# A change to a kernel

A Trainium2 kernel in raw Bass. Each change is traced through the code before it is run; then its result is given, and at the end why.

## The inputs

From the reference program:

~~~python
D_MODEL = 1024
BATCH = 1
SEQ = 256
DEPTH = 2
CONV_WIDTH = 512
CONV_HEADS = 8
CONV_HEAD_DIM = CONV_WIDTH // CONV_HEADS
CONV_K = 3
GMLP_WIDTH = 512
GMLP_HEADS = 4
GMLP_HEAD_DIM = GMLP_WIDTH // GMLP_HEADS
CHUNK = 128
MIX_WIDTH = CONV_WIDTH + GMLP_WIDTH
IN_PROJ_WIDTH = 3 * CONV_WIDTH + 2 * GMLP_WIDTH
D_FF_DENSE = 2816
N_EXPERTS = 8
TOP_K = 2
D_FF_EXPERT = 3584
N_DENSE = (DEPTH + 1) // 2
N_MOE = DEPTH // 2
ALPHA = (2 * DEPTH) ** 0.25
BETA = (8 * DEPTH) ** -0.25
LN_EPS = 1e-5
RMS_EPS = 1e-6
kernel_name = "hybrid_conv_sgu_moe_deepnorm"
_drawn_inputs = setup_inputs
def setup_inputs(seed: int = 0) -> dict:
    key = jax.random.key(seed)
    ks = jax.random.split(key, 24)
    n = jax.random.normal
    f32 = jnp.float32
    return {
        "x": n(ks[0], (BATCH, SEQ, D_MODEL), f32),
        "w_in": n(ks[1], (DEPTH, D_MODEL, IN_PROJ_WIDTH), f32) * D_MODEL ** -0.5,
        "conv_w": n(ks[2], (DEPTH, CONV_K, CONV_WIDTH), f32) * CONV_K ** -0.5,
        "v_g": 1.0 + 0.01 * n(ks[3], (DEPTH, GMLP_WIDTH), f32),
        "v_b": 0.01 * n(ks[4], (DEPTH, GMLP_WIDTH), f32),
        "w_s": n(ks[5], (DEPTH, GMLP_HEADS, CHUNK, CHUNK), f32) * CHUNK ** -0.5,
        "b_s": 1.0 + 0.01 * n(ks[6], (DEPTH, GMLP_HEADS, CHUNK), f32),
        "out_g": 1.0 + 0.01 * n(ks[7], (DEPTH, MIX_WIDTH), f32),
        "w_out": n(ks[8], (DEPTH, MIX_WIDTH, D_MODEL), f32) * (BETA * MIX_WIDTH ** -0.5),
        "ln1_g": 1.0 + 0.01 * n(ks[9], (DEPTH, D_MODEL), f32),
        "ln1_b": 0.01 * n(ks[10], (DEPTH, D_MODEL), f32),
        "ln2_g": 1.0 + 0.01 * n(ks[11], (DEPTH, D_MODEL), f32),
        "ln2_b": 0.01 * n(ks[12], (DEPTH, D_MODEL), f32),
        "w_gate": n(ks[13], (N_DENSE, D_MODEL, D_FF_DENSE), f32) * D_MODEL ** -0.5,
        "w_up": n(ks[14], (N_DENSE, D_MODEL, D_FF_DENSE), f32) * D_MODEL ** -0.5,
        "w_down": n(ks[15], (N_DENSE, D_FF_DENSE, D_MODEL), f32) * (BETA * D_FF_DENSE ** -0.5),
        "w_router": n(ks[16], (N_MOE, D_MODEL, N_EXPERTS), f32) * D_MODEL ** -0.5,
        "we_gate": n(ks[17], (N_MOE, N_EXPERTS, D_MODEL, D_FF_EXPERT), f32) * D_MODEL ** -0.5,
        "we_up": n(ks[18], (N_MOE, N_EXPERTS, D_MODEL, D_FF_EXPERT), f32) * D_MODEL ** -0.5,
        "we_down": n(ks[19], (N_MOE, N_EXPERTS, D_FF_EXPERT, D_MODEL), f32) * (BETA * D_FF_EXPERT ** -0.5),
    }
def setup_inputs(seed=0):
    import zlib
    import numpy as np
    out = dict(_drawn_inputs(seed))
    spreads = {}
    factors = {'v_g': 8.0,
     'v_b': 8.0,
     'b_s': 8.0,
     'out_g': 8.0,
     'ln1_g': 3.076,
     'ln1_b': 2.963,
     'ln2_g': 3.458,
     'ln2_b': 3.134}
    for name, (base, spread) in spreads.items():
        noise = np.random.default_rng([zlib.crc32(name.encode()), seed]).standard_normal(out[name].shape)
        drawn = base * np.exp(spread * noise) if base else spread * noise
        out[name] = __import__('jax').numpy.asarray(drawn.astype(out[name].dtype))
    for name, factor in factors.items():
        out[name] = (out[name] * factor).astype(out[name].dtype)
    return out
~~~

## The kernel

This version passes the check below. Parts that the changes do not touch are left out, as marked.

~~~python
import concourse.bass as bass
from concourse import mybir
from contextlib import ExitStack
P = 128
BANK = 512
DEPTH = 2
ALPHA = (2 * DEPTH) ** 0.25
LN_EPS = 1e-5
RMS_EPS = 1e-6
TOP_K = 2
def hybrid_trunk_kernel(nc, x_in, w_in, conv_w, v_g, v_b, w_s, b_s, out_g, w_out, ln1_g, ln1_b, ln2_g, ln2_b,
                        w_gate, w_up, w_down, w_router, we_gate, we_up, we_down, out):
    f32 = mybir.dt.float32
    f32r = mybir.dt.float32r
    i32 = mybir.dt.int32
# ... lines 16 to 19 left out
    _, TOK, D = x_in.shape
    NT = TOK // P
    KD = D // P
    CW = conv_w.shape[2]
    TAPS = conv_w.shape[1]
    CB = CW // P
    GW = v_g.shape[1]
    HEADS = w_s.shape[1]
    E = we_gate.shape[1]
    FF_D = w_gate.shape[2]
    FF_E = we_gate.shape[3]
    CONV_HD = 64
    PIECE = 2048
    RING = 6
    PARTS = 4
    HALF = 2 * P
    COL = 512
    MIX = 2 * 5 + 4
    GROUPS = FF_D // HALF
    STEPS = FF_E // COL
    N_STEPS = E * STEPS
    E_PIECES = 6 * STEPS
    MOE_PIECES = 6 * N_STEPS
    DENSE_AT = MIX
# ... lines 44 to 49 stand in the diff
        return dense_gate(j) + 1
    def dense_down(j):
        return dense_gate(j + 1) + 2 if j < GROUPS - 1 else MIX1_AT - 1
    def step_at(i):
        return MOE_AT + (6 * i - 2 if i else 0)
    def step_down(i):
        return step_at(i + 1) + 4 if i < N_STEPS - 1 else MOE_AT + MOE_PIECES - 2
    ctx = ExitStack()
    with ctx:
        def sb(name, shape, dt=f32):
            return ctx.enter_context(nc.sbuf_tensor(name, shape, dt))
        def sem(name):
            return ctx.enter_context(nc.semaphore(name))
        raw = sb("raw", [P, RING, PIECE])
        w_hi = sb("w_hi", [P, PARTS, PIECE], f32r)
        w_lo = sb("w_lo", [P, PARTS, PIECE], f32r)
# ... lines 66 to 73 left out
        ident = sb("ident", [P, P])
        mean_conv = sb("mean_conv", [P, P])
        mean_gmlp = sb("mean_gmlp", [P, P])
        before = sb("before", [P, P])
        ones = sb("ones", [P, P])
        N_CHAN = DEPTH * (TAPS * CB + KD)
        chan_rows = sb("chan_rows", [N_CHAN, P])
        chan = sb("chan", [P, N_CHAN])
        wr = sb("wr", [P, KD, E])
# ... lines 83 to 91 stand in the diff
            work = early("work", [P, 4112])
            v_rows = early("v_rows", [P, 2, GW])
            bs_rows = early("bs_rows", [P, DEPTH, HEADS, P])
            wsT = early("wsT", [P, DEPTH * HEADS, P])
        hT_hi = sb("hT_hi", [P, COL], f32r)
        hT_lo = sb("hT_lo", [P, COL], f32r)
# ... lines 98 to 109 left out
        ws_raw = y_work[:, 0:1024].rearrange("p (l s) -> p l s", s=P)
# ... lines 111 to 113 left out
        h_e = y_work[:, 1024:2048].rearrange("p (i f) -> p i f", i=2)
        xT = work[:, 0:2048].rearrange("p (k t) -> p k t", k=KD)
        xT_hi, xT_lo, y_hi, y_lo = (
            a[:, :].rearrange("p (k t) -> p k t", k=KD) for a in (t_hi, t_lo, a_hi, a_lo))
        x_hi, x_lo = (a[:, :].rearrange("p (n d) -> p n d", n=NT) for a in (t_hi, t_lo))
        xg_hi, xg_lo = (a[:, :].rearrange("p (i k t) -> p i k t", i=2, k=KD) for a in (a_hi, a_lo))
        h_hi, h_lo = (a[:, 0:4 * TOK].rearrange("p (i b t) -> p i b t", i=2, b=2) for a in (a_hi, a_lo))
        stats = small[:, 0:12]
# ... lines 122 to 127 stand in the diff
        tmp_e = small[:, 80:96].rearrange("p (n e) -> p n e", n=NT)
        rest = small[:, 96:112].rearrange("p (n e) -> p n e", n=NT)
        combine = small[:, 112:128].rearrange("p (n e) -> p n e", n=NT)
        mask = small[:, 128:144].rearrange("p (n e) -> p n e", n=NT)
# ... lines 132 to 140 left out
        most = small[:, 180:181]
# ... lines 142 to 147 left out
        accp = ctx.enter_context(nc.psum_tensor("accp", [P, 4, BANK], f32))
        turn = ctx.enter_context(nc.psum_tensor("turn", [P, 4, BANK], f32))
# ... lines 150 to 162 stand in the diff
        ident_zero, ident_ready, consts_ready, before_ones, ws_masked, mean_conv_ready = (
            sem(n) for n in ("ident_zero", "ident_ready", "consts_ready", "before_ones", "ws_masked",
                             "mean_conv_ready"))
        x_transposed, ws_transposed, chan_transposed = sem("x_transposed"), sem("ws_transposed"), sem("chan_transposed")
        wsT_ready, chan_ready, xT_hi_ready, xT_ready = (
            sem(n) for n in ("wsT_ready", "chan_ready", "xT_hi_ready", "xT_ready"))
        z_done, v_gelu, v_var, v_rstd, v_ready, cg_ready, q_ready, zb_ready, y_conv_raw = (
            sem(n) for n in ("z_done", "v_gelu", "v_var", "v_rstd", "v_ready", "cg_ready", "q_ready", "zb_ready",
                             "y_conv_raw"))
        u_gelu, y_gmlp_raw, conv_squared, gmlp_squared = (
            sem(n) for n in ("u_gelu", "y_gmlp_raw", "conv_squared", "gmlp_squared"))
        conv_mean, gmlp_mean, rms_log, rms_ready, y_normed, y_hi_ready, y_ready = (
# ... lines 175 to 177 left out
        logits_done, gap_ready, gap_exp, mask_ready, pos_done, counts_ready, pick_ready, x_hi_ready, x_lo_ready = (
            sem(n) for n in ("logits_done", "gap_ready", "gap_exp", "mask_ready", "pos_done", "counts_ready",
                             "pick_ready", "x_hi_ready", "x_lo_ready"))
        gathered, xg_hi_ready, xg_lo_ready, xg_piece, xg_copied = (
            sem(n) for n in ("gathered", "xg_hi_ready", "xg_lo_ready", "xg_piece", "xg_copied"))
        slots_written, slots_read = sem("slots_written"), sem("slots_read")
        e_silu, e_h, e_hT, e_hT_hi, e_hT_lo, ys_hi_ready, ys_ready, scattered, acc_added = (
            sem(n) for n in ("e_silu", "e_h", "e_hT", "e_hT_hi", "e_hT_lo", "ys_hi_ready", "ys_ready", "scattered",
                             "acc_added"))
        over_loaded, over_hi, over_split, over_used, over_pick, over_gathered, over_xg = (
            sem(n) for n in ("over_loaded", "over_hi", "over_split", "over_used", "over_pick", "over_gathered",
                             "over_xg"))
        over_silu, over_h, over_hT, over_hT_hi, over_hT_lo, over_ys_hi, over_ys, over_scattered, over_added = (
            sem(n) for n in ("over_silu", "over_h", "over_hT", "over_hT_hi", "over_hT_lo", "over_ys_hi", "over_ys",
                             "over_scattered", "over_added"))
        out_scaled, out0_ready, out1_ready = sem("out_scaled"), sem("out0_ready"), sem("out1_ready")
# ... lines 194 to 199 stand in the diff
            return NT + 4 * e + j
        def over_piece(e, j):
            return e * E_PIECES + (j + 1)
        SCATTER = [(n, half) for n in range(NT) for half in range(2)]
        block = ctx.enter_context(nc.Block())
        @block.sync
# ... lines 206 to 212 stand in the diff
                return w[:, c0:c0 + HALF].rearrange("(k p) f -> p k f", p=P)
            def rows(w, r0):
                return w[r0:r0 + HALF, :].rearrange("(j p) d -> p j d", p=P)
# ... lines 216 to 239 stand in the diff
                load(dense_up(j), columns(w_up[0], j * HALF))
                if j:
                    load(dense_down(j - 1), rows(w_down[0], (j - 1) * HALF))
            load(dense_down(GROUPS - 1), rows(w_down[0], (GROUPS - 1) * HALF))
# ... lines 244 to 258 left out
            for n, half, ready, count in ((0, 1, out1_ready, 1), (0, 0, out0_ready, 1), (1, 0, out1_ready, 2),
                                          (1, 1, out1_ready, 3)):
                cols = slice(half * BANK, (half + 1) * BANK)
                sp.wait_ge(ready, count)
                sp.dma_start(out[0, n * P:(n + 1) * P, cols], x[:, n, cols]).then_inc(out_written, 16)
            sp.wait_ge(out_written, 16 * 2 * NT)
        @block.gpsimd
        def _(pool):
            nc.gpsimd.memset(ident[:], 0.0).then_inc(ident_zero, 1)
# ... lines 268 to 275 stand in the diff
            nc.gpsimd.iota(slot_iota[:], pattern=[[1, TOK]], base=0, channel_multiplier=0,
                           allow_small_or_imprecise_dtypes=True)
# ... lines 278 to 282 left out
            pool.wait_ge(ws_loaded, 16)
            nc.gpsimd.affine_select(out=ws_raw, in_=ws_raw, compare_op=ALU.is_ge, fill=0.0, base=0,
# ... lines 285 to 291 stand in the diff
                    power(ln_var, ln_rstd, 2 + n, NT * number + n + 1)
                pool.wait_ge(ln_norm, transposed(number, 1, 1))
                for i, a in enumerate(following):
# ... lines 295 to 317 left out
        def _(act):
            r0 = 0
            for src in (conv_w.rearrange("l k (c p) -> (l k c) p", p=P),
                        out_g.rearrange("l (c p) -> (l c) p", p=P)):
                n = src.shape[0]
# ... lines 323 to 329 stand in the diff
            def splits(first, last):
                for p in range(first, last + 1):
                    split_hi(p)
            def used(p):
                act.wait_ge(piece_used, upto(p))
            def round_xT(build, n, half, source):
                nc.scalar.copy(xT_hi[:, 4 * half:4 * half + 4, n * P:(n + 1) * P], source).then_inc(xT_hi_ready, 1)
            def round_tile(build, n):
# ... lines 338 to 350 stand in the diff
                    used(at + 2 + i)
                    nc.scalar.copy(cg[:, 2 * i:2 * i + 2, :],
                                   turn_half[:, 4 + 2 * i:6 + 2 * i, :]).then_inc(cg_ready, 1)
                    split_hi(at + 6 + i)
# ... lines 355 to 359 left out
                splits(at + 11, at + 12)
                def roots(group, mean_sem, means, buf):
# ... lines 362 to 368 stand in the diff
                                             scale=-0.5).then_inc(rms_ready, 1)
                def round_y(group, i):
                    act.wait_ge(y_normed, 4 * l + 2 * group + i + 1)
                    c = CB * group + 2 * i
                    nc.scalar.copy(y_hi[:, c:c + 2, :], y[:, c:c + 2, :]).then_inc(y_hi_ready, 1)
# ... lines 374 to 392 left out
                if l == 0:
                    round_tile(1, 0)
                    splits(DENSE_AT + 2, DENSE_AT + 3)
                    round_tile(1, 1)
                    for j in range(GROUPS):
# ... lines 398 to 407 stand in the diff
                                h_hi_ready, 1)
# ... lines 409 to 416 stand in the diff
            for n in range(NT):
                for half in range(2):
                    act.wait_ge(x_transposed, transposed(3, n, half))
                    nc.scalar.copy(xT[:, 4 * half:4 * half + 4, n * P:(n + 1) * P],
                                   turn[:, 2 * n + half, :].rearrange("p (k t) -> p k t", t=P)).then_inc(rows_copied, 1)
                act.wait_ge(ln_norm, transposed(2, n, 1))
                nc.scalar.copy(x_hi[:, n, :], x[:, n, :]).then_inc(x_hi_ready, 1)
                split_hi(MOE_AT + 2 + n)
            act.wait_ge(gap_ready, 1)
            nc.scalar.activation(exp_gap, gap, ACT.Exp).then_inc(gap_exp, 1)
# ... lines 427 to 439 stand in the diff
            def copy_pick(e):
                act.wait_ge(slots_written, e + 1)
                nc.scalar.copy(pickT[:], accp[:, 3, 0:TOK]).then_inc(slots_read, 1)
            def copy_tokens(e, j):
                act.wait_ge(xg_piece, 4 * (e - 1) + j + 1)
                half = slice(4 * (j % 2), 4 * (j % 2) + 4)
                part = xg_lo if j // 2 else xg_hi
                nc.scalar.copy(part[:, e % 2, half, :], misc_half).then_inc(xg_copied, 1)
# ... lines 448 to 459 left out
            for i in range(N_STEPS):
# ... lines 461 to 469 left out
                else:
                    split_hi(b + 4)
                    for n in range(NT):
                        act.wait_ge(x_lo_ready, NT)
# ... lines 474 to 480 stand in the diff
                    if j >= 2:
                        act.wait_ge(over_split, over_piece(e, j - 2))
                    act.dma_start(raw[:, j % 2, :].rearrange("p (k f) -> p k f", k=src.shape[1]),
                                  src).then_inc(over_loaded, 16)
                def round_piece(j):
                    act.wait_ge(over_loaded, e * (16 * E_PIECES) + 16 * (j + 1))
                    if j >= PARTS:
                        act.wait_ge(over_used, over_piece(e, j - PARTS))
# ... lines 489 to 496 stand in the diff
                        for half in range(2):
                            load(6 * s + 2 * i + half,
# ... lines 499 to 501 left out
                    nc.scalar.activation(silu_e[:, 0, :], turn[:, 0, :], ACT.Silu).then_inc(over_silu, 1)
                    act.wait_ge(over_hT, e * STEPS + (s + 1))
                    nc.scalar.copy(hT_hi[:], accp[:, 2, :]).then_inc(over_hT_hi, 1)
                    for half in range(2):
                        load(6 * s + 4 + half, wd[:, 4 * s + 2 * half:4 * s + 2 * half + 2, :])
                        round_piece(6 * s + 4 + half)
                act.wait_ge(over_used, over_piece(e, E_PIECES - 1))
# ... lines 509 to 515 stand in the diff
        @block.vector
        def _(dve):
# ... lines 518 to 521 left out
                dve.wait_ge(dve_step, steps[0])
# ... lines 523 to 529 stand in the diff
                    split_lo(p)
            def used(p):
                dve.wait_ge(piece_used, upto(p))
            def rest_of_xT(build, n, half, source):
                dve.wait_ge(xT_hi_ready, transposed(build, n, half))
                at = slice(n * P, (n + 1) * P)
                rest_of(xT_lo[:, 4 * half:4 * half + 4, at], source,
                        xT_hi[:, 4 * half:4 * half + 4, at]).then_inc(xT_ready, 1)
            def rest_of_tile(build, n):
                for half in range(2):
                    rest_of_xT(build, n, half, turn[:, 2 * n + half, :].rearrange("p (k t) -> p k t", t=P))
# ... lines 541 to 548 left out
            def layer_norm(number, last_piece):
                def sums(n, half):
# ... lines 551 to 556 left out
                    cols = slice(half * BANK, (half + 1) * BANK)
# ... lines 558 to 560 left out
                def normalise(n):
                    variance(n, 2 + n, 2, LN_EPS, ln_var)
                    for half in range(2):
                        cols = slice(half * BANK, (half + 1) * BANK)
# ... lines 565 to 569 left out
                    for half in range(2):
                        cols = slice(half * BANK, (half + 1) * BANK)
# ... lines 572 to 574 left out
                build = number + 1
# ... lines 576 to 592 left out
            for h in range(P // CONV_HD):
# ... lines 594 to 602 stand in the diff
                dve.wait_ge(vrows_reloaded if l else vrows_loaded, 32)
                for n in range(NT):
                    dve.wait_ge(v_gelu, NT * l + n + 1)
                    statistics(v[:, n, :], n, n, GW, LN_EPS, v_var)
# ... lines 607 to 643 left out
                def over_rms(group, buf):
                    c0 = CB * group
# ... lines 646 to 681 left out
                if l == 0:
                    splits(DENSE_AT + 2, DENSE_AT + 3)
                    for j in range(GROUPS):
                        p = DENSE_AT + 3 * j + 3
                        if j:
# ... lines 687 to 699 stand in the diff
                dve.wait_ge(x_hi_ready, n + 1)
                rest_of(x_lo[:, n, :], x[:, n, :], x_hi[:, n, :]).then_inc(x_lo_ready, 1)
            low_rows(0)
            split_lo(MOE_AT + 2)
# ... lines 704 to 723 left out
            choose(0)
# ... lines 725 to 735 stand in the diff
            step(nc.vector.reciprocal(g_first, den))
# ... lines 737 to 740 left out
            def times_up(i):
                dve.wait_ge(e_silu, i + 1)
                used(step_at(i) + 3)
                nc.vector.tensor_tensor(h_e[:, i % 2, :], turn[:, 2 * (i % 2) + 1, :], silu_e[:, i % 2, :],
                                        ALU.mult).then_inc(e_h, 1)
# ... lines 746 to 751 stand in the diff
            def accumulate(e, j, bank):
                n, half = SCATTER[j]
                cols = slice(half * BANK, (half + 1) * BANK)
                dve.wait_ge(acc_added, added(e))
                dve.wait_ge(scattered, 4 * e + j + 1)
                nc.vector.scalar_tensor_tensor(out=x[:, n, cols], in0=bank, scalar=combine[:, n, e:e + 1],
                                               in1=x[:, n, cols], op0=ALU.mult, op1=ALU.add).then_inc(acc_added, 1)
# ... lines 759 to 771 left out
            for i in range(N_STEPS):
                b = step_at(i)
                if i:
# ... lines 775 to 778 left out
                    splits(b + 5, b + 6)
                else:
                    split_lo(b + 4)
# ... lines 782 to 788 stand in the diff
                    accumulate(E - 1, j, turn[:, j, :])
            def overflow(e):
# ... lines 791 to 794 left out
                def rest_of_piece(j):
                    dve.wait_ge(over_hi, over_piece(e, j))
                    rest_of(w_lo[:, j % PARTS, :], raw[:, j % 2, :], w_hi[:, j % PARTS, :]).then_inc(over_split, 1)
# ... lines 798 to 809 left out
                for j, (n, half) in enumerate(SCATTER):
                    cols = slice(half * BANK, (half + 1) * BANK)
# ... lines 812 to 836 left out
            for n, half in ((0, 1), (1, 0), (1, 1)):
                cols = slice(half * BANK, (half + 1) * BANK)
                nc.vector.scalar_tensor_tensor(out=x[:, n, cols], in0=x[:, n, cols], scalar=rstd[:, 2 + n:3 + n],
                                               in1=ln_rows[:, 1, cols], op0=ALU.mult, op1=ALU.add).then_inc(out1_ready, 1)
# ... lines 841 to 847 stand in the diff
            def split_rows(p):
                return [a.rearrange("p (j d) -> p j d", j=2) for a in split(p)]
            def product(to, left, right, start, stop, **group):
                (lh, ll), (rh, rl) = left, right
                nc.tensor.matmul(to, lh, rh, start=start, stop=False, **group)
# ... lines 853 to 862 stand in the diff
                        last = nc.tensor.transpose(turn[:, 2 * n + half, k * P:(k + 1) * P], x[:, n, cols], ident[:])
                    last.then_inc(x_transposed, 1)
            def tile_columns(p, build, n, to):
                wh, wl = split_columns(p)
                tile = slice(n * P, (n + 1) * P)
                for k in range(KD):
                    if k in (0, KD // 2):
                        pe.wait_ge(xT_hi_ready, transposed(build, n, 2 * k // KD))
                    nc.tensor.matmul(to, xT_hi[:, k, tile], wh[:, k, :], start=(k == 0), stop=False)
                    nc.tensor.matmul(to, xT_hi[:, k, tile], wl[:, k, :], start=False, stop=False)
# ... lines 873 to 878 stand in the diff
                wh, wl = split_columns(p)
                for b in range(2):
                    at = slice(b * P, (b + 1) * P)
# ... lines 882 to 884 left out
                last.then_inc(piece_used, 1)
# ... lines 886 to 888 left out
            def rows_product(n, half, wd, left, first, last_one):
                cols = slice(half * BANK, (half + 1) * BANK)
# ... lines 891 to 902 left out
            def last_rows(pieces, build):
                for n in range(NT):
                    for i, (p, left, ready) in enumerate(pieces):
                        if n == 0:
                            pe.wait_ge(*ready)
                        wd = split_rows(p)
                        for half in range(2):
                            if n and i and half:
                                transpose_x(build, 0)
                            last = rows_product(n, half, wd, left, False, i == 1)
                            if i and not (n and half):
# ... lines 914 to 931 stand in the diff
                    pe.wait_ge(chan_loaded, 16 * 2)
                    pe.wait_ge(v_gelu, NT)
                    nc.tensor.transpose(accp[:, 1, 0:N_CHAN], chan_rows[:],
                                        ident[0:N_CHAN, 0:N_CHAN]).then_inc(chan_transposed, 1)
# ... lines 936 to 1021 left out
            def gather(part, to, k0, k1):
                for k in range(k0, k1):
                    for n in range(NT):
                        last = nc.tensor.matmul(to[:, k - k0, :], part[:, n, k * P:(k + 1) * P], pick[:, n, :],
                                                start=(n == 0), stop=(n == NT - 1))
                return last
# ... lines 1028 to 1031 left out
            def transpose_h(h):
                for b in range(COL // P):
                    last = nc.tensor.transpose(accp[:, 2, b * P:(b + 1) * P], h[:, b * P:(b + 1) * P], ident[:])
                return last
            def half_step(to, half, xg, w):
                wh, wl = [a.rearrange("p (k f) -> p k f", k=KD // 2) for a in w]
# ... lines 1038 to 1041 left out
            def half_down(half, w, first, last_one):
                wh, wl = [a.rearrange("p (j d) -> p j d", j=2) for a in w]
                for j in range(2):
                    at = (2 * half + j) * P
                    for c in range(2):
                        cols = slice(c * BANK, (c + 1) * BANK)
# ... lines 1048 to 1050 left out
            def scatter(j, to):
                n, half = SCATTER[j]
                cols = slice(half * BANK, (half + 1) * BANK)
# ... lines 1054 to 1056 left out
            def rows_step(i, which):
                e = i // STEPS
                for half in range(2):
                    half_step(turn[:, 2 * (i % 2) + which, :], half, (xg_hi[:, e % 2], xg_lo[:, e % 2]),
                              split(step_at(i) + 2 * which + half)).then_inc(piece_used, 1)
            def down(i):
                s = i % STEPS
                pe.wait_ge(e_hT_lo, i + 1)
# ... lines 1065 to 1070 stand in the diff
                pe.wait_ge(ys_ready, e + 1)
                pe.wait_ge(acc_added, added(e, j))
                pe.wait_ge(xg_copied, 4 * min(e + 1, E - 1))
                scatter(j, accp[:, 3, :]).then_inc(scattered, 1)
            def gather_piece(e, j):
# ... lines 1076 to 1079 left out
                k0 = 4 * (j % 2)
# ... lines 1081 to 1097 left out
            def first_gate():
                w = [[a.rearrange("p (k f) -> p k f", k=KD // 2) for a in split(MOE_AT + half)] for half in range(2)]
                for k in range(KD):
                    if k in (0, KD // 2):
                        pe.wait_ge(xg_hi_ready, 2 * k // KD + 1)
                    wh, wl = w[2 * k // KD]
                    nc.tensor.matmul(turn[:, 0, :], xg_hi[:, 0, k, :], wh[:, k % 4, :], start=(k == 0), stop=False)
                    nc.tensor.matmul(turn[:, 0, :], xg_hi[:, 0, k, :], wl[:, k % 4, :], start=False, stop=False)
                for k in range(KD):
                    if k in (0, KD // 2):
                        pe.wait_ge(xg_lo_ready, 2 * k // KD + 1)
                    last = nc.tensor.matmul(turn[:, 0, :], xg_lo[:, 0, k, :], w[2 * k // KD][0][:, k % 4, :],
                                            start=False, stop=(k == KD - 1))
# ... lines 1111 to 1117 stand in the diff
            for i in range(N_STEPS + 1):
                if i == 0:
                    first_gate()
                elif i < N_STEPS:
# ... lines 1122 to 1128 stand in the diff
                    rows_step(i, 1)
                    after_up(i)
# ... lines 1131 to 1134 left out
            pe.wait_ge(ys_ready, E)
            for j in range(4):
# ... lines 1137 to 1144 stand in the diff
                    for j in range(4):
                        pe.wait_ge(over_split, over_piece(e, 6 * s + j))
                        half_step(turn[:, j // 2, :], j % 2, (xg_hi[:, 0], xg_lo[:, 0]),
                                  [a[:, (6 * s + j) % PARTS, :] for a in (w_hi, w_lo)]).then_inc(over_used, 1)
                    pe.wait_ge(over_h, e * STEPS + (s + 1))
                    transpose_h(h_e[:, 0, :]).then_inc(over_hT, 1)
                    pe.wait_ge(over_hT_lo, e * STEPS + (s + 1))
                    for half in range(2):
                        pe.wait_ge(over_split, over_piece(e, 6 * s + 4 + half))
                        part = (6 * s + 4 + half) % PARTS
# ... lines 1155 to 1181 left out
~~~

## The check

Each version is built for the chip and then run in the instruction-level simulator with its race detector on. The run must end, and the outputs must be finite and agree with the reference within bounds. A version can fail by a data race, a semaphore race, a deadlock, NaN or inf, wrong values, a read of memory that it has not written, or a refusal by the build. The simulator fills memory that was never written with NaN and refuses most reads of bytes that still belong to an earlier tile.

## Change 1, to the kernel above

~~~diff
--- before.py
+++ after.py
@@ -44,6 +44,7 @@
     MIX1_AT = DENSE_AT + 3 * GROUPS
     MOE_AT = MIX1_AT + MIX
     assert FF_D % HALF == 0 and FF_E % COL == 0 and STEPS > 5
+    FIRST = ((0, 0, 2), (0, 2, 4), (0, 4, 6), (0, 6, 8), (1, 0, 4), (1, 4, 8))
     def dense_gate(j):
         return DENSE_AT + (3 * j - 1 if j else 0)
     def dense_up(j):
@@ -83,9 +84,7 @@
         slot_iota = sb("slot_iota", [P, TOK])
         rank = sb("rank", [P, NT, E])
         small = sb("small", [P, 208])
-        eps_rms = sb("eps_rms", [P, 1])
-        neg_half = sb("neg_half", [P, 1])
-        most_i = sb("most_i", [1, 1], i32)
+        most_i = sb("most_i", [1, 16], i32)
         with ExitStack() as mixers:
             def early(name, shape):
                 return mixers.enter_context(nc.sbuf_tensor(name, shape, f32))
@@ -122,6 +121,8 @@
         mv = [small[:, 12:14], small[:, 14:16]]
         var_eps = small[:, 16:20]
         rstd = small[:, 20:24]
+        eps_rms = small[:, 24:25]
+        neg_half = small[:, 25:26]
         logits = small[:, 32:48].rearrange("p (n e) -> p n e", n=NT)
         first_oh = small[:, 48:64].rearrange("p (n e) -> p n e", n=NT)
         second_oh = small[:, 64:80].rearrange("p (n e) -> p n e", n=NT)
@@ -150,13 +151,15 @@
         acc_half = accp[:, :, :].rearrange("p b (c s) -> p (b c) s", c=2)
         turn_half = turn[:, :, :].rearrange("p b (c s) -> p (b c) s", c=2)
         y_sum = accp[:, 0:2, :].rearrange("p b c -> p (b c)")
-        first_hi, first_lo = (turn[:, 2 * i:2 * i + 2, :].rearrange("p b (k t) -> p (b k) t", t=P) for i in range(2))
+        slots_hi, slots_lo = (turn[:, 2 * i:2 * i + 2, :].rearrange("p b (k t) -> p (b k) t", t=P) for i in range(2))
         misc_half = accp[:, 3, :].rearrange("p (k t) -> p k t", t=P)
         slot_filled = [sem(f"slot_filled{i}") for i in range(RING)]
         rows_copied, h_turned = sem("rows_copied"), sem("h_turned")
         vrows_reloaded, ln_reloaded = sem("vrows_reloaded"), sem("ln_reloaded")
         hi_done, split_done, piece_used = sem("hi_done"), sem("split_done"), sem("piece_used")
-        x_loaded = [sem(f"x_loaded{n}") for n in range(NT)]
+        x_loaded = [[sem(f"x_loaded{n}{half}") for half in range(2)] for n in range(NT)]
+        first_filled = [sem(f"first_filled{c}") for c in range(len(FIRST))]
+        first_hi, first_split, v0_done = sem("first_hi"), sem("first_split"), sem("v0_done")
         ws_loaded, chan_loaded, vrows_loaded, bs_loaded, ln_loaded, wr_loaded = (
             sem(n) for n in ("ws_loaded", "chan_loaded", "vrows_loaded", "bs_loaded", "ln_loaded",
                              "wr_loaded"))
@@ -194,6 +197,10 @@
         out_written, dve_step = sem("out_written"), sem("dve_step")
         def upto(p):
             return p + 1
+        def split_of(p):
+            return (first_split, (4, 6)[p]) if p < 2 else (split_done, p - 1)
+        def fills(p):
+            return p // RING + (1 if p % RING > 1 else 0)
         def transposed(build, n, half=1):
             return 2 * (NT * build + n) + half + 1
         def added(e, j=0):
@@ -206,7 +213,7 @@
         def _(sp):
             def load(p, src):
                 if p >= RING:
-                    sp.wait_ge(split_done, upto(p - RING))
+                    sp.wait_ge(*split_of(p - RING))
                 dst = raw[:, p % RING, :].rearrange("p (k f) -> p k f", k=src.shape[1])
                 sp.dma_start(dst, src).then_inc(slot_filled[p % RING], 16)
             def columns(w, c0):
@@ -216,24 +223,37 @@
             def mixer(at, l, between):
                 for i, c0 in enumerate((3 * CW + GW, CW, 2 * CW, 0, 3 * CW)):
                     for half in range(2):
-                        load(at + 2 * i + half, columns(w_in[l], c0 + half * HALF))
+                        if l or i:
+                            load(at + 2 * i + half, columns(w_in[l], c0 + half * HALF))
                     between(i)
                 for i in range(4):
                     load(at + 10 + i, rows(w_out[l], i * HALF))
             def small_inputs(i):
+                if i == 2:
+                    sp.dma_start(ws_raw, w_s.rearrange("l h t s -> t (l h) s")).then_inc(ws_loaded, 16)
                 if i == 1:
-                    sp.dma_start(ws_raw, w_s.rearrange("l h t s -> t (l h) s")).then_inc(ws_loaded, 16)
-                if i == 0:
                     for j, a in enumerate((v_g, v_b)):
                         sp.dma_start(v_rows[:, j, :], a[0].partition_broadcast(P)).then_inc(vrows_loaded, 16)
-                if i == 2:
+                if i == 3:
                     sp.dma_start(bs_rows[:], b_s.partition_broadcast(P)).then_inc(bs_loaded, 16)
                 if i == 4:
                     for j, a in enumerate((ln1_g, ln1_b)):
                         sp.dma_start(ln_rows[:, j, :], a[0].partition_broadcast(P)).then_inc(ln_loaded, 16)
                     sp.dma_start(wr[:], w_router[0].rearrange("(k p) e -> p k e", p=P)).then_inc(wr_loaded, 16)
-            for n in range(NT):
-                sp.dma_start(x[:, n, :], x_in[0, n * P:(n + 1) * P, :]).then_inc(x_loaded[n], 16)
+            def load_x(n):
+                for half in range(2):
+                    cols = slice(half * BANK, (half + 1) * BANK)
+                    sp.dma_start(x[:, n, cols], x_in[0, n * P:(n + 1) * P, cols]).then_inc(x_loaded[n][half], 16)
+            def load_first(p):
+                src = columns(w_in[0], 3 * CW + GW + p * HALF)
+                dst = raw[:, p, :].rearrange("p (k f) -> p k f", k=KD)
+                for c, (piece, k0, k1) in enumerate(FIRST):
+                    if piece == p:
+                        sp.dma_start(dst[:, k0:k1, :], src[:, k0:k1, :]).then_inc(first_filled[c], 16)
+            load_x(0)
+            load_first(0)
+            load_x(1)
+            load_first(1)
             mixer(0, 0, small_inputs)
             for j in range(GROUPS):
                 load(dense_gate(j), columns(w_gate[0], j * HALF))
@@ -268,8 +288,8 @@
             pool.wait_ge(ident_zero, 1)
             nc.gpsimd.affine_select(out=ident[:], in_=ident[:], compare_op=ALU.not_equal, fill=1.0, base=0,
                                     pattern=[[-1, P]], channel_multiplier=1).then_inc(ident_ready, 1)
-            nc.gpsimd.memset(neg_half[:], -0.5)
-            nc.gpsimd.memset(eps_rms[:], RMS_EPS)
+            nc.gpsimd.memset(neg_half, -0.5)
+            nc.gpsimd.memset(eps_rms, RMS_EPS)
             nc.gpsimd.memset(mean_gmlp[:], 1.0 / P)
             nc.gpsimd.memset(before[:], 1.0)
             nc.gpsimd.memset(ones[:], 1.0)
@@ -285,7 +305,7 @@
                                     pattern=[[0, DEPTH * HEADS], [-1, P]], channel_multiplier=1).then_inc(ws_masked, 1)
             def power(var_sem, rstd_sem, at, n):
                 pool.wait_ge(var_sem, n)
-                nc.gpsimd.tensor_tensor(rstd[:, at:at + 1], var_eps[:, at:at + 1], neg_half[:],
+                nc.gpsimd.tensor_tensor(rstd[:, at:at + 1], var_eps[:, at:at + 1], neg_half,
                                         ALU.pow).then_inc(rstd_sem, 1)
             def layer_norm(number, following):
                 for n in range(NT):
@@ -323,7 +343,7 @@
                 act.dma_start(chan_rows[r0:r0 + n, :], src).then_inc(chan_loaded, 16)
                 r0 += n
             def split_hi(p):
-                act.wait_ge(slot_filled[p % RING], 16 * (p // RING + 1))
+                act.wait_ge(slot_filled[p % RING], 16 * fills(p))
                 if p >= PARTS:
                     act.wait_ge(piece_used, upto(p - PARTS))
                 nc.scalar.copy(w_hi[:, p % PARTS, :], raw[:, p % RING, :]).then_inc(hi_done, 1)
@@ -338,13 +358,23 @@
                 for half in range(2):
                     act.wait_ge(x_transposed, transposed(build, n, half))
                     round_xT(build, n, half, turn[:, 2 * n + half, :].rearrange("p (k t) -> p k t", t=P))
+            def first_parts(p):
+                for c, (piece, k0, k1) in enumerate(FIRST):
+                    if piece == p:
+                        act.wait_ge(first_filled[c], 16)
+                        part = slice(k0 * HALF, k1 * HALF)
+                        nc.scalar.copy(w_hi[:, p, part], raw[:, p, part]).then_inc(first_hi, 1)
             for n in range(NT):
                 round_tile(0, n)
-            splits(0, 3)
+                first_parts(n)
+            splits(2, 3)
             for l in range(DEPTH):
                 at = l * MIX1_AT
                 for n in range(NT):
-                    used(at + n)
+                    if n:
+                        used(at + 1)
+                    else:
+                        act.wait_ge(v0_done, l + 1)
                     nc.scalar.activation(v[:, n, :], accp[:, n, :], ACT.Gelu).then_inc(v_gelu, 1)
                     split_hi(at + 4 + n)
                 for i in range(2):
@@ -362,7 +392,7 @@
                     for i in range(2):
                         act.wait_ge(mean_sem, 2 * l + i + 1)
                         nc.scalar.activation(buf[:, 2 * i:2 * i + 2, :], means[:, 2 * i:2 * i + 2, :],
-                                             ACT.Ln, bias=eps_rms[:]).then_inc(rms_log, 1)
+                                             ACT.Ln, bias=eps_rms).then_inc(rms_log, 1)
                     for i in range(2):
                         act.wait_ge(rms_log, 4 * l + 2 * group + i + 1)
                         nc.scalar.activation(buf[:, 2 * i:2 * i + 2, :], buf[:, 2 * i:2 * i + 2, :], ACT.Exp,
@@ -398,10 +428,11 @@
                         p = DENSE_AT + 3 * j + 3
                         if j:
                             split_hi(p)
-                        used(dense_up(j))
+                        used(dense_up(j) if j < GROUPS - 1 else dense_gate(j))
                         gate = accp[:, 0:2, 0:HALF] if j == 0 else turn_half[:, 4 * (j % 2):4 * (j % 2) + 2, :]
                         nc.scalar.activation(silu_buf[:, j % 2], gate, ACT.Silu).then_inc(silu_ready, 1)
-                        split_hi(p + 1)
+                        if j < GROUPS - 1:
+                            split_hi(p + 1)
                         if j == 0:
                             act.wait_ge(h_turned, 1)
                             nc.scalar.copy(h_hi[:, 0], accp[:, 2, :].rearrange("p (b t) -> p b t", b=2)).then_inc(
@@ -409,8 +440,7 @@
                         else:
                             act.wait_ge(h_whole, j + 1)
                             nc.scalar.copy(h_hi[:, j % 2], h_buf[:, j % 2]).then_inc(h_hi_ready, 1)
-                        if j < GROUPS - 1:
-                            split_hi(p + 2)
+                        split_hi(p + 2 if j < GROUPS - 1 else p + 1)
                     round_tile(2, 0)
                     splits(MIX1_AT + 2, MIX1_AT + 3)
                     round_tile(2, 1)
@@ -427,13 +457,20 @@
             for half in range(2):
                 act.wait_ge(gathered, half + 1)
                 nc.scalar.copy(xg_hi[:, 0, 4 * half:4 * half + 4, :],
-                               first_hi[:, 4 * half:4 * half + 4, :]).then_inc(xg_hi_ready, 1)
+                               slots_hi[:, 4 * half:4 * half + 4, :]).then_inc(xg_hi_ready, 1)
             def silu_step(i):
                 used(step_at(i) + 1)
                 nc.scalar.activation(silu_e[:, i % 2, :], turn[:, 2 * (i % 2), :], ACT.Silu).then_inc(e_silu, 1)
             def round_h(i):
                 act.wait_ge(e_hT, i + 1)
                 nc.scalar.copy(hT_hi[:], accp[:, 2, :]).then_inc(e_hT_hi, 1)
+            def round_last_h():
+                act.wait_ge(e_hT, N_STEPS)
+                for half in range(2):
+                    if half:
+                        used(step_down(N_STEPS - 2) + 1)
+                    cols = slice(half * HALF, (half + 1) * HALF)
+                    nc.scalar.copy(hT_hi[:, cols], accp[:, 2, cols]).then_inc(e_hT_hi, 1)
             def round_ys(e):
                 used(step_down(STEPS * (e + 1) - 1) + 1)
                 nc.scalar.copy(ys_hi[:], y_sum).then_inc(ys_hi_ready, 1)
@@ -474,7 +511,7 @@
                         nc.scalar.activation(x[:, n, :], x[:, n, :], ACT.Copy, scale=ALPHA).then_inc(acc_added, 1)
                 after_up(i)
             split_hi(MOE_AT + MOE_PIECES - 1)
-            round_h(N_STEPS - 1)
+            round_last_h()
             round_ys(E - 1)
             def overflow(e):
                 def load(j, src):
@@ -489,8 +526,8 @@
                     nc.scalar.copy(w_hi[:, j % PARTS, :], raw[:, j % 2, :]).then_inc(over_hi, 1)
                 wg, wu, wd = (w[0, ds(e, 1)].rearrange("o (k p) f -> p (o k) f", p=P) for w in (we_gate, we_up, we_down))
                 act.wait_ge(over_gathered, e + 1)
-                nc.scalar.copy(xg_hi[:, 0], first_hi).then_inc(over_xg, 1)
-                nc.scalar.copy(xg_lo[:, 0], first_lo).then_inc(over_xg, 1)
+                nc.scalar.copy(xg_hi[:, 0], slots_hi).then_inc(over_xg, 1)
+                nc.scalar.copy(xg_lo[:, 0], slots_lo).then_inc(over_xg, 1)
                 nc.scalar.copy(pickT[:], accp[:, 3, 0:TOK]).then_inc(over_xg, 1)
                 for s in range(STEPS):
                     for i, w in enumerate((wg, wu)):
@@ -509,7 +546,7 @@
                 nc.scalar.copy(ys_hi[:], y_sum).then_inc(over_ys_hi, 1)
             fullest = act.value_load(most_i[0:1, 0:1], min_val=0, max_val=TOK)
             with act.If(fullest > P):
-                act.wait_ge(split_done, upto(MOE_AT + MOE_PIECES - 1))
+                act.wait_ge(*split_of(MOE_AT + MOE_PIECES - 1))
                 act.wait_ge(acc_added, added(E))
                 with act.Fori(0, E) as e:
                     overflow(e)
@@ -523,7 +560,7 @@
             def rest_of(out, whole, hi):
                 return nc.vector.tensor_tensor(out, whole, hi.bitcast(f32), ALU.subtract)
             def split_lo(p):
-                dve.wait_ge(hi_done, upto(p))
+                dve.wait_ge(hi_done, p - 1)
                 rest_of(w_lo[:, p % PARTS, :], raw[:, p % RING, :], w_hi[:, p % PARTS, :]).then_inc(split_done, 1)
             def splits(first, last):
                 for p in range(first, last + 1):
@@ -594,9 +631,20 @@
                 a = h * CONV_HD
                 last = nc.vector.memset(mean_conv[a:a + CONV_HD, a:a + CONV_HD], 1.0 / CONV_HD)
             last.then_inc(mean_conv_ready, 1)
-            for n in range(NT):
-                rest_of_tile(0, n)
-            splits(0, 3)
+            def first_part(c):
+                p, k0, k1 = FIRST[c]
+                dve.wait_ge(first_hi, c + 1)
+                part = slice(k0 * HALF, k1 * HALF)
+                rest_of(w_lo[:, p, part], raw[:, p, part], w_hi[:, p, part]).then_inc(first_split, 1)
+            for half in range(2):
+                rest_of_xT(0, 0, half, turn[:, half, :].rearrange("p (k t) -> p k t", t=P))
+                first_part(half)
+            first_part(2)
+            first_part(3)
+            rest_of_tile(0, 1)
+            first_part(4)
+            first_part(5)
+            splits(2, 3)
             for l in range(DEPTH):
                 at = l * MIX1_AT
                 nc.vector.memset(q[:, :, 0:TAPS - 1], 0.0)
@@ -687,13 +735,14 @@
                             split_lo(p)
                         up = accp[:, 0:2, HALF:BANK] if j == 0 else turn_half[:, 4 * (j % 2) + 2:4 * (j % 2) + 4, :]
                         dve.wait_ge(silu_ready, j + 1)
+                        used(dense_up(j))
                         nc.vector.tensor_tensor(h_buf[:, j % 2], up, silu_buf[:, j % 2], ALU.mult).then_inc(h_whole, 1)
-                        split_lo(p + 1)
+                        if j < GROUPS - 1:
+                            split_lo(p + 1)
                         dve.wait_ge(h_hi_ready, j + 1)
                         whole = accp[:, 2, :].rearrange("p (b t) -> p b t", b=2) if j == 0 else h_buf[:, j % 2]
                         rest_of(h_lo[:, j % 2], whole, h_hi[:, j % 2]).then_inc(h_ready, 1)
-                        if j < GROUPS - 1:
-                            split_lo(p + 2)
+                        split_lo(p + 2 if j < GROUPS - 1 else p + 1)
                     layer_norm(1, MIX1_AT - 1)
                     splits(MIX1_AT + 2, MIX1_AT + 3)
             def low_rows(n):
@@ -725,11 +774,11 @@
             low_rows(1)
             dve.wait_ge(pos_done, 2)
             step(nc.vector.tensor_reduce(most[0:1, :], accp[0:1, 3, 0:E], X, ALU.max))
-            nc.vector.tensor_copy(most_i[:], most[0:1, :]).then_inc(counts_ready, 1)
+            nc.vector.tensor_copy(most_i[0:1, 0:1], most[0:1, :]).then_inc(counts_ready, 1)
             for half in range(2):
                 dve.wait_ge(gathered, half + 3)
                 nc.vector.tensor_copy(xg_lo[:, 0, 4 * half:4 * half + 4, :],
-                                      first_lo[:, 4 * half:4 * half + 4, :]).then_inc(xg_lo_ready, 1)
+                                      slots_lo[:, 4 * half:4 * half + 4, :]).then_inc(xg_lo_ready, 1)
             split_lo(MOE_AT + 3)
             dve.wait_ge(gap_exp, 1)
             step(nc.vector.tensor_scalar_add(den, exp_gap, 1.0))
@@ -746,6 +795,11 @@
             def rest_of_h(i):
                 dve.wait_ge(e_hT_hi, i + 1)
                 rest_of(hT_lo[:], accp[:, 2, :], hT_hi[:]).then_inc(e_hT_lo, 1)
+            def rest_of_last_h():
+                for half in range(2):
+                    dve.wait_ge(e_hT_hi, N_STEPS + half)
+                    cols = slice(half * HALF, (half + 1) * HALF)
+                    rest_of(hT_lo[:, cols], accp[:, 2, cols], hT_hi[:, cols]).then_inc(e_hT_lo, 1)
             def rest_of_ys(e):
                 dve.wait_ge(ys_hi_ready, e + 1)
                 rest_of(ys_lo[:], y_sum, ys_hi[:]).then_inc(ys_ready, 1)
@@ -782,7 +836,7 @@
                 times_up(i)
                 after_up(i)
             split_lo(MOE_AT + MOE_PIECES - 1)
-            rest_of_h(N_STEPS - 1)
+            rest_of_last_h()
             def finish_experts():
                 rest_of_ys(E - 1)
                 for j in range(4):
@@ -841,7 +895,7 @@
         @block.tensor
         def _(pe):
             def split(p):
-                pe.wait_ge(split_done, upto(p))
+                pe.wait_ge(*split_of(p))
                 return w_hi[:, p % PARTS, :], w_lo[:, p % PARTS, :]
             def split_columns(p):
                 return [a.rearrange("p (k f) -> p k f", k=KD) for a in split(p)]
@@ -853,10 +907,10 @@
                 nc.tensor.matmul(to, lh, rl, start=False, stop=False, **group)
                 return nc.tensor.matmul(to, ll, rh, start=False, stop=stop, **group)
             def transpose_x(build, n):
-                if build == 0:
-                    pe.wait_ge(x_loaded[n], 16)
                 for half in range(2):
-                    if build:
+                    if build == 0:
+                        pe.wait_ge(x_loaded[n][half], 16)
+                    else:
                         pe.wait_ge(ln_norm, transposed(build - 1, n, half))
                     for k in range(4):
                         cols = slice((4 * half + k) * P, (4 * half + k + 1) * P)
@@ -873,6 +927,27 @@
                 for k in range(KD):
                     if k in (0, KD // 2):
                         pe.wait_ge(xT_ready, transposed(build, n, 2 * k // KD))
+                    last = nc.tensor.matmul(to, xT_lo[:, k, tile], wh[:, k, :], start=False, stop=(k == KD - 1))
+                return last
+            def first_columns(p, n, to, before_last=None):
+                tile = slice(n * P, (n + 1) * P)
+                wh, wl = [a[:, p, :].rearrange("p (k f) -> p k f", k=KD) for a in (w_hi, w_lo)]
+                for c, (piece, k0, k1) in enumerate(FIRST):
+                    if piece != p:
+                        continue
+                    if k1 == KD and before_last is not None:
+                        before_last()
+                    pe.wait_ge(first_hi, c + 1)
+                    for k in range(k0, k1):
+                        if k in (0, KD // 2):
+                            pe.wait_ge(xT_hi_ready, transposed(0, n, 2 * k // KD))
+                        nc.tensor.matmul(to, xT_hi[:, k, tile], wh[:, k, :], start=(k == 0), stop=False)
+                    pe.wait_ge(first_split, c + 1)
+                    for k in range(k0, k1):
+                        nc.tensor.matmul(to, xT_hi[:, k, tile], wl[:, k, :], start=False, stop=False)
+                for k in range(KD):
+                    if k in (0, KD // 2):
+                        pe.wait_ge(xT_ready, transposed(0, n, 2 * k // KD))
                     last = nc.tensor.matmul(to, xT_lo[:, k, tile], wh[:, k, :], start=False, stop=(k == KD - 1))
                 return last
             def two_blocks(p, to):
@@ -914,18 +989,32 @@
                                 last.then_inc(sum_done, 1)
                         if n:
                             last.then_inc(piece_used, 1)
+            def warm(count):
+                for _ in range(count):
+                    nc.tensor.matmul(turn[:, 3, 0:P], ident[:], ident[:], start=True, stop=True)
             pe.wait_ge(ident_ready, 1)
-            for n in range(NT):
-                transpose_x(0, n)
+            warm(6)
+            transpose_x(0, 0)
+            warm(4)
+            for half in range(2):
+                for n in range(NT):
+                    last = first_columns(half, n, accp[:, n, half * HALF:(half + 1) * HALF],
+                                         (lambda: transpose_x(0, 1)) if half == 0 and n == 0 else None)
+                    if n:
+                        last.then_inc(piece_used, 1)
+                    elif half:
+                        last.then_inc(v0_done, 1)
             for l in range(DEPTH):
                 at = l * MIX1_AT
-                for n in range(NT):
-                    if l and n:
+                for n in range(NT if l else 0):
+                    if n:
                         transpose_x(2, 1)
                     for half in range(2):
-                        last = tile_columns(at + half, 2 * l, n, accp[:, n, half * HALF:(half + 1) * HALF])
+                        last = tile_columns(at + half, 2, n, accp[:, n, half * HALF:(half + 1) * HALF])
                         if n:
                             last.then_inc(piece_used, 1)
+                        elif half:
+                            last.then_inc(v0_done, 1)
                 for i in range(2):
                     two_blocks(at + 2 + i, turn_half[:, 4 + 2 * i:6 + 2 * i, :])
                 if l == 0:
@@ -1065,6 +1154,11 @@
                 if i == 0:
                     pe.wait_ge(counts_ready, 1)
                 for half in range(2):
+                    if half and i == N_STEPS - 2:
+                        pe.wait_ge(e_h, N_STEPS)
+                        transpose_h(h_e[:, (N_STEPS - 1) % 2, :]).then_inc(e_hT, 1)
+                    if half and i == N_STEPS - 1:
+                        pe.wait_ge(e_hT_lo, N_STEPS + 1)
                     half_down(half, split(step_down(i) + half), s == 0 and half == 0,
                               s == STEPS - 1 and half == 1).then_inc(piece_used, 1)
             def scatter_piece(e, j):
@@ -1111,7 +1205,7 @@
                     if k % 4 == 3:
                         last.then_inc(piece_used, 1)
             pe.wait_ge(pick_ready, 1)
-            for part, to, ready in ((x_hi, first_hi, x_hi_ready), (x_lo, first_lo, x_lo_ready)):
+            for part, to, ready in ((x_hi, slots_hi, x_hi_ready), (x_lo, slots_lo, x_lo_ready)):
                 pe.wait_ge(ready, NT)
                 for half in range(2):
                     gather(part, to[:, 4 * half:4 * half + 4, :], 4 * half, 4 * half + 4).then_inc(gathered, 1)
@@ -1122,7 +1216,7 @@
                     if i % STEPS == 0:
                         pe.wait_ge(xg_copied, 4 * (i // STEPS))
                     rows_step(i, 0)
-                if i:
+                if 0 < i < N_STEPS:
                     pe.wait_ge(e_h, i)
                     transpose_h(h_e[:, (i - 1) % 2, :]).then_inc(e_hT, 1)
                 if i < N_STEPS:
@@ -1137,8 +1231,8 @@
                 scatter(j, turn[:, j, :]).then_inc(scattered, 1)
             def overflow(e):
                 pe.wait_ge(over_pick, e + 1)
-                gather(x_hi, first_hi, 0, KD)
-                gather(x_lo, first_lo, 0, KD)
+                gather(x_hi, slots_hi, 0, KD)
+                gather(x_lo, slots_lo, 0, KD)
                 transpose_pick().then_inc(over_gathered, 1)
                 pe.wait_ge(over_xg, e * 3 + 3)
                 for s in range(STEPS):
~~~

### Trace

1. Hunks in order.
- `FIRST`: six k-ranges of pieces 0 and 1.
- `eps_rms`, `neg_half` move to `small[:, 24:25]`, `[25:26]`; `most_i` becomes [1, 16].
- Views renamed `slots_hi/lo`; new semaphores `x_loaded[n][half]`, `first_filled[c]`, `first_hi`, `first_split`, `v0_done`.
- `split_of`, `fills`: new counts for `split_done`, `slot_filled`.
- SP: x in halves, pieces 0 and 1 in parts, `v_rows`, `ws_raw` and `bs_rows` one slot later.
- Pool: operands renamed.
- ACT: `first_parts`; Gelu n=0 waits on `v0_done`; last dense group reordered; `round_last_h` on `accp` bank 2.
- DVE: `hi_done` wait `p - 1`; `first_part`; `used(dense_up(j))`; `rest_of_last_h` on bank 2.
- PE: `first_columns`, `warm` into `turn` bank 3, `v0_done`, last `transpose_h` moved into `down(N_STEPS - 2)`.

2. Counts. Do the shifted counts meet the right increments? Pieces 0 and 1 no longer raise `slot_filled`, `hi_done` or `split_done`. `fills(2)` = 1, `fills(6)` = 1 (first increment of `slot_filled[0]`), `fills(7)` = 1, `fills(8)` = 2, `fills(12)` = 2. `hi_done` and `split_done` first rise at p = 2, so `p - 1` gives 1 there. `split_of(0)` = (`first_split`, 4), `split_of(1)` = (`first_split`, 6): four parts, then two. `load(6)` overwrites `raw` slot 0 after `first_split` 4, which follows both readers. Every `x_loaded[n][half]` and `first_filled[c]` carries a single DMA. The counts agree.

3. Constants. Printed views of `small` cover 0:24, 32:144 and 180:181, so columns 24 and 25 are free among them; lines 132 to 140 and 142 to 147 are left out. Pool memsets both columns where it wrote the old tensors. `value_load` reads `most_i[0:1, 0:1]`, the element DVE writes. Two tensors go and one grows to 64 bytes, so no space sum is needed.

4. Opening, liveness. ACT: `round_tile(0,0)`, parts 0 to 3, `round_tile(0,1)`, parts 4, 5. DVE: xT(0,0), part 0, xT(0,1), parts 1 to 3, tile 1, parts 4, 5. PE in `first_columns(0,0)` waits `first_hi` 1..3 and `first_split` 1..3, runs `transpose_x(0, 1)` before c = 3, then waits for 4. Can ACT's wait for `x_transposed` 3 block `first_hi` 4? No: part 3 precedes `round_tile(0,1)` in ACT's stream. `first_columns(0,1)` needs `xT_hi_ready` 3, 4 and `xT_ready` 3, 4, all available after that transpose. SP's first blocking wait is `load(6)`; `v_rows` and `ws_raw` are issued before it, `bs_rows` after it, and no `first_part` needs `bs_loaded` in the printed lines. No cycle forms.

5. Opening, PSUM. `warm` writes `turn` bank 3 while ACT and DVE read banks 0 and 1; bank 3 is next written by `transpose_x(0, 1)` on PE and read only after `x_transposed` 4. On each bank DVE follows ACT through `xT_hi_ready`. Groups run accp0[0:256], accp1[0:256], accp0[256:512], accp1[256:512]. The second `start=True` in a bank clears bits only, and the first group there has ended, so its data stays. `piece_used` reaches 1 after the second group and 2 after the fourth; `v0_done` comes after the third. Gelu n=0 reads bank 0 while PE writes bank 1. `split_hi(4)` waits `piece_used` 1, after the last read of part 0. For l = 1, `v0_done` 2 follows both halves of bank 0. What `v` aliases is left out. The printed accesses are all ordered.

6. Last dense group, j = 10, with D = DENSE_AT = 14: gate 43, up 44, down(9) 45, down(10) 46, p = 47. `split_hi(47)` waits `piece_used` 44, the gate, as does `used(43)`. Silu reads `turn_half[0:2]`, bank 0, while PE writes up into `turn_half[2:4]`, bank 1. DVE reads bank 1 after the added `used(dense_up(j))`. Piece 48 is split once, after the `h_hi` copy, on both engines, and waits for piece 44. This closes.

7. Last expert step, order. N_STEPS = 56; relative to MOE_AT, b = step_at(55) = 328, step_down(54) = 332, step_down(55) = 334. In `down(54)` PE waits `e_hT_lo` 55, so DVE's read of bank 2 for step 54 is over before the moved transpose overwrites it. The wait `e_h` 56 needs `times_up(55)`, behind `splits(333, 334)`, which need `piece_used` for 329 and 330, and `used(331)`; none needs piece 333. Parts of both loops are left out; the printed ones do not deadlock. ACT half 0 writes `hT_hi[:, 0:256]` after `e_hT` 56. The Trainium skill, "PSUM — Partial Sum Buffer", states that matmuls start and complete in program order, so `half_down(0)` of step 54 has finished reading those columns. Half 1 waits `used(333)`, the reader of 256:512. `down(55)` waits `e_hT_lo` 56 and 57 for the two halves. The SBUF side is sound.

8. Last expert step, bank 2. ACT runs `nc.scalar.copy(hT_hi[:, cols], accp[:, 2, cols])` twice: half 0 raises `e_hT_hi` to 56, half 1 to 57. DVE runs `dve.wait_ge(e_hT_hi, N_STEPS + half)` and then `rest_of(hT_lo[:, cols], accp[:, 2, cols], ...)`. At 56, DVE reads accp[:, 2, 0:256]. Is ACT's read of accp[:, 2, 256:512] ordered against it? Its only wait is `used(333)`. Piece 333 on PE waits `split_done` for 333, `e_h` 56 and `e_hT_lo` 55, all raised by DVE before `rest_of_last_h`. PE waits `e_hT_lo` 56 only in `down(55)`, after piece 333. DVE half 0 does not wait for 57. So nothing orders the two reads in either direction. Both cover all 128 partitions of one 2 KiB bank. The same page states that a ScalarE read with a VectorE read on one bank × quadrant is a collision, at disjoint columns too, and that the guard must be by bank, not by address. `round_h` and `rest_of_h` read the whole bank one after the other; the split into halves removes that order.

9. Remaining hunks. The `slots_*` renames keep the same views, and `first_hi` now names only the semaphore in the printed lines. The `If` wait becomes (`split_done`, p - 1), the final count. `0 < i < N_STEPS` drops the transpose that moved, so `e_hT` still ends at 56.

10. Weighing. Steps 2 to 7 and 9 close on printed lines. Step 8 leaves two engines unordered on `accp` bank 2, on every schedule as far as semaphores go. In time, DVE's short read may end before piece 333 releases ACT, and both accesses are reads of disjoint columns, so values could come out right; a detector that goes by bytes or by actual overlap would stay silent. One that follows ordering per bank reports it. The forecast is a PSUM bank conflict at the last expert step, with a pass as the second likeliest result.

Verdict before the run: it fails with a data race (chance of passing: 34 in 100).

### Result

The version failed with a data race.

~~~text
PsumBankConflict: PSUM bank conflict (core 0): Activation READ(accp) and the earlier DVE READ(accp) both use PSUM bank 2, partitions 0-31, and nothing orders them: the earlier instruction is DVE instruction #785 and engine Activation is only synchronized with DVE instructions through #783.
Prior Instruction I-4804 : DVE TensorTensor wait:S[e_hT_hi]>=56 out=[dt.float32r@hT_lo_set:[[512, 128], [1, 256]]] in=[dt.float32@accp_set+1024:[[2048, 128], [1, 256]], dt.float32@hT_hi_set:[[512, 128], [1, 256]]] op=AluOpType.subtract  update:S[e_hT_lo]++1
Current Instruction I-2613 : ACT TensorCopy wait:S[piece_used]>=395 out=[dt.float32r@hT_hi_set+256:[[512, 128], [1, 256]]] in=[dt.float32@accp_set+1280:[[2048, 128], [1, 256]]]  update:S[e_hT_hi]++1
~~~

## Trying a fix

Step 8 found this fault. DVE #785 is half 0 of `rest_of_last_h`, released by `e_hT_hi` 56; ACT's current read is half 1 of `round_last_h`, released by `piece_used` 395 = 61 + 333 + 1. ACT half 1 must wait for `e_hT_lo` 56, which DVE half 0 raises.

~~~diff
--- before.py
+++ after.py
@@ -470,4 +470,5 @@
                     if half:
                         used(step_down(N_STEPS - 2) + 1)
+                        act.wait_ge(e_hT_lo, N_STEPS)
                     cols = slice(half * HALF, (half + 1) * HALF)
                     nc.scalar.copy(hT_hi[:, cols], accp[:, 2, cols]).then_inc(e_hT_hi, 1)
~~~

Bank 2 is now read in the order ACT half 0, DVE half 0, ACT half 1, DVE half 1. No cycle forms: DVE half 0 needs only `e_hT_hi` 56, and piece 333 needs `e_hT_lo` 55. The increment to 57 follows ACT's wait through `e_hT_hi` 57, so the count is safe. No space is added. The remaining risk is a second fault in left-out lines that this report hid; a pass is likely. Chance of passing: 86 in 100.

The patched version passed the check.

The run confirms that the added wait cures the fault in the simulator; it was not run on a chip. One wait is enough, since DVE's half 1 already waited for ACT's half 1. It gives up only the overlap of ACT's second copy with DVE's first subtract; the halves, the moved transpose and the other hunks stay. No run tested those hunks alone. The printed lines show no second place to mend.

## Why change 1 failed

The rule that decides the case comes from the Trainium skill, "PSUM — Partial Sum Buffer": two engines on one bank × quadrant must be ordered, even for two reads of disjoint columns. Before the change `round_h` read the whole bank in one instruction, and `rest_of_h` waited for it. On a chip, if the reads overlap in time, that page gives a `PSUM_COLLISION` error and wrong read data; whether they would overlap here is not run.

The trace in hindsight. Step 8 decided it: it named both reads of bank 2 and showed that neither wait orders them. One inference in step 3 does not follow: two 4-byte columns go and `most_i` grows from 4 to 64 bytes, so by the printed shapes the sum per partition rises by 52 bytes, and the build shows that it fits. The result settles step 10's doubt: the detector goes by ordering per bank, not by bytes, since the two reads cover disjoint columns and the ground that the message gives is that nothing orders them. The patched version differs only by the one wait and passes, so the simulator finds no fault in what steps 2 to 7 and 9 examined. Steps 3 to 7 rested partly on left-out lines, so step 10 says too much when it says that they close on printed lines. Left out are the remaining `small` views, DVE's and PE's unprinted waits, the alias of `v`, PE's dense loop, and the expert loops.

To carry over. When a PSUM read shared by ScalarE and VectorE is split into column halves to pipeline the two engines, check that each half on one engine is ordered against every half on the other in the same bank × quadrant. Disjoint columns and read-only access do not exempt the pair, and writes, TensorE's too, fall under the same rule between two engines.
